# A change to a kernel

A Trainium2 kernel in raw Bass. Each change is traced through the code before it is run; then its result is given, and at the end why.

## The inputs

From the reference program:

~~~python
D_MODEL = 1024
BATCH = 1
SEQ = 256
DEPTH = 2
ATTN_HEADS = 8
HEAD_DIM = 64
ATTN_WIDTH = ATTN_HEADS * HEAD_DIM
LRU_BLOCKS = 8
LRU_BLOCK_W = 64
LRU_WIDTH = LRU_BLOCKS * LRU_BLOCK_W
MIX_WIDTH = ATTN_WIDTH + LRU_WIDTH
IN_COLS = 3 * ATTN_WIDTH + 2 * LRU_WIDTH
DILATED_PAIRS = ((128, 1), (512, 4), (2048, 16))
Q_BLOCK = 128
ROT_DIM = HEAD_DIM // 4
ROPE_THETA = 500000.0
ATTN_SCALE = 1.0 / math.sqrt(HEAD_DIM)
NEG_INF = -1e30
CONV_W = 4
LRU_C = 8.0
D_FF = 3584
N_EXPERTS = 8
TOP_K = 2
N_DENSE = (DEPTH + 1) // 2
N_MOE = DEPTH // 2
RMS_EPS = 1e-6
kernel_name = "hymba_dilated_rglru_moe_trunk"
_drawn_inputs = setup_inputs
def setup_inputs(seed: int = 0) -> dict:
    key = jax.random.key(seed)
    ks = jax.random.split(key, 26)
    f32 = jnp.float32
    def nrm(k, shape, fan_in):
        return jax.random.normal(k, shape, f32) * (fan_in ** -0.5)
    def gain(k, shape):
        return 1.0 + 0.02 * jax.random.normal(k, shape, f32)
    x = jax.random.normal(ks[0], (BATCH, SEQ, D_MODEL), f32)
    offset = jax.random.randint(ks[1], (BATCH, 1), 0, 4096, dtype=jnp.int32)
    positions = (offset + jnp.arange(SEQ, dtype=jnp.int32)[None, :]).astype(jnp.int32)
    u = jax.random.uniform(ks[2], (DEPTH, LRU_WIDTH), f32, 0.9, 0.999)
    a0 = u ** (1.0 / LRU_C)
    lru_lambda = jnp.log(a0) - jnp.log1p(-a0)
    return {
        "x": x,
        "positions": positions,
        "pre_mix_g": gain(ks[3], (DEPTH, D_MODEL)),
        "w_in": nrm(ks[4], (DEPTH, D_MODEL, IN_COLS), D_MODEL),
        "conv_w": nrm(ks[5], (DEPTH, CONV_W, LRU_WIDTH), CONV_W),
        "conv_b": 0.02 * jax.random.normal(ks[6], (DEPTH, LRU_WIDTH), f32),
        "w_rgate": nrm(ks[7], (DEPTH, LRU_BLOCKS, LRU_BLOCK_W, LRU_BLOCK_W), LRU_BLOCK_W),
        "b_rgate": 0.02 * jax.random.normal(ks[8], (DEPTH, LRU_WIDTH), f32),
        "w_igate": nrm(ks[9], (DEPTH, LRU_BLOCKS, LRU_BLOCK_W, LRU_BLOCK_W), LRU_BLOCK_W),
        "b_igate": 0.02 * jax.random.normal(ks[10], (DEPTH, LRU_WIDTH), f32),
        "lru_lambda": lru_lambda,
        "attn_out_g": gain(ks[11], (DEPTH, ATTN_WIDTH)),
        "lru_out_g": gain(ks[12], (DEPTH, LRU_WIDTH)),
        "w_out": nrm(ks[13], (DEPTH, MIX_WIDTH, D_MODEL), MIX_WIDTH),
        "post_mix_g": gain(ks[14], (DEPTH, D_MODEL)),
        "pre_ffn_g": gain(ks[15], (DEPTH, D_MODEL)),
        "post_ffn_g": gain(ks[16], (DEPTH, D_MODEL)),
        "dense_w_gate": nrm(ks[17], (N_DENSE, D_MODEL, D_FF), D_MODEL),
        "dense_w_up": nrm(ks[18], (N_DENSE, D_MODEL, D_FF), D_MODEL),
        "dense_w_down": nrm(ks[19], (N_DENSE, D_FF, D_MODEL), D_FF),
        "router_w": nrm(ks[20], (N_MOE, D_MODEL, N_EXPERTS), D_MODEL),
        "moe_w_gate": nrm(ks[21], (N_MOE, N_EXPERTS, D_MODEL, D_FF), D_MODEL),
        "moe_w_up": nrm(ks[22], (N_MOE, N_EXPERTS, D_MODEL, D_FF), D_MODEL),
        "moe_w_down": nrm(ks[23], (N_MOE, N_EXPERTS, D_FF, D_MODEL), D_FF),
    }
def setup_inputs(seed=0):
    import zlib
    import numpy as np
    out = dict(_drawn_inputs(seed))
    spreads = {}
    factors = {'b_rgate': 8.0, 'b_igate': 8.0}
    for name, (base, spread) in spreads.items():
        noise = np.random.default_rng([zlib.crc32(name.encode()), seed]).standard_normal(out[name].shape)
        drawn = base * np.exp(spread * noise) if base else spread * noise
        out[name] = __import__('jax').numpy.asarray(drawn.astype(out[name].dtype))
    for name, factor in factors.items():
        out[name] = (out[name] * factor).astype(out[name].dtype)
    return out
~~~

## The kernel

This version passes the check below. Parts that the changes do not touch are left out, as marked.

~~~python
from contextlib import ExitStack
import math
import numpy as np
import concourse.bass as bass
from concourse import mybir
F32 = mybir.dt.float32
F32R = mybir.dt.float32r
I32 = mybir.dt.int32
ALU = mybir.AluOpType
ACT = mybir.ActivationFunctionType
AX_X = mybir.AxisListType.X
P = 128
T = 256
TT = T // P
D = 1024
DK = D // P
# ... lines 17 to 29 left out
UCOLS = 2048
HCOLS = UCOLS // 2
RING = 7
AHEAD = 7
FC = UCOLS // DK
NCH = FF // FC
FPC = FC // P
# ... lines 37 to 47 left out
def dense_units():
    order = [("gate", 0), ("up", 0)]
    for c in range(1, NCH):
        order += [("gate", c), ("up", c), ("down", c - 1)]
    return order + [("down", NCH - 1)]
def expert_units():
    def two(kind, c):
        return [(kind, c, 0), (kind, c, 1)]
    order = two("gate", 0) + two("up", 0)
    for c in range(1, ENC):
        order += two("gate", c) + two("up", c) + two("down", c - 1)
    return order + two("down", ENC - 1)
# ... lines 60 to 62 left out
PRE = []
# ... lines 64 to 69 left out
assert NEU % RING == 0 and (2 * NEU) % AHEAD == 0
PRE_AT = {u: n for n, u in enumerate(PRE)}
# ... lines 72 to 75 left out
CONST_COLS = [("ident", P), ("tri", P), ("iota", P), ("mask", T), ("inv_freq", HALF),
              ("first", EXPERTS), ("chunk0", NCAND), ("cand_e", NCAND), ("nth", NEXTRA),
              ("row0", EXPERTS), ("row_gap", EXPERTS), ("last", EXPERTS)]
def columns(table):
    at, out = 0, {}
    for name, n in table:
        out[name] = (at, at + n)
        at += n
    return out, at
PAR, NPAR = columns(PARAM_COLS)
CON, NCON = columns(CONST_COLS)
def constants():
# ... lines 88 to 92 left out
    put("ident", p == np.arange(P)[None, :])
# ... lines 94 to 108 left out
PRE_MIX, ATTN, POST_MIX, PRE_FFN, POST_FFN = range(5)
STATS = [(0, PRE_MIX, _t) for _t in range(TT)]
for _l in range(LAYERS):
    STATS += [(_l, ATTN, _t) for _t in range(TT)]
    STATS += [(_l, w, _t) for _t in range(TT) for w in (POST_MIX, PRE_FFN)]
    STATS += [s for _t in range(TT) for s in ((_l, POST_FFN, _t), (_l + 1, PRE_MIX, _t)) if s[0] < LAYERS]
STAT_AT = {s: n for n, s in enumerate(STATS)}
def stat(layer, which, tt):
    return STAT_AT[layer, which, tt]
def build(nc, x, positions, consts, params, gains, attn_gains, gate_blocks, in_units, out_units,
          dense_gate, dense_up, dense_down, moe_gate, moe_up, moe_down, out):
    with ExitStack() as ctx:
        def sb(name, shape, dt=F32):
            return ctx.enter_context(nc.sbuf_tensor(name, shape, dt))
        def sem(name):
            return ctx.enter_context(nc.semaphore(name))
        ring = sb("ring", [P, RING, UCOLS])
        w_hi = sb("w_hi", [P, AHEAD, HCOLS], F32R)
        w_lo = sb("w_lo", [P, AHEAD, HCOLS], F32R)
# ... lines 128 to 139 left out
        act_hi = sb("act_hi", [P, 4, T], F32R)
        act_lo = sb("act_lo", [P, 4, T], F32R)
# ... lines 142 to 194 left out
        silu = flat(lru_a).rearrange("p (a c) -> p a c", a=2)
        prod = flat(lru_b).rearrange("p (a c) -> p a c", a=2)
# ... lines 197 to 200 left out
        gate_sum = flat(lru_d)[:, 0:FPC * T].rearrange("p (f t) -> p f t", f=FPC)
# ... lines 202 to 204 left out
        q_hi, k_hi = act_hi, act_lo
        q_lo, k_lo = (q_lo0[:, :, :], hT_lo[:, 0:2, :]), (k_lo0[:, :, :], hT_hi[:, 0:2, :])
        psum = ctx.enter_context(nc.psum_tensor("psum", [P, 8, 512], F32))
        ps = [psum[:, i, :] for i in range(8)]
        COMB_BANKS = (2, 3, 6, 7)
        SCORE_BANKS = (0, 4)
# ... lines 211 to 216 left out
        ident = cc("ident")
# ... lines 218 to 226 left out
        lo_ready = sem("lo_ready")
        half_done = sem("half_done")
# ... lines 229 to 265 left out
        probs_ready = sem("probs_ready")
        probs_tr = sem("probs_tr")
        probsT_ready = sem("probsT_ready")
        pv_done = sem("pv_done")
        o_ready = sem("o_ready")
        on_ready = sem("on_ready")
        o_tr = sem("o_tr")
        mixA_hi = sem("mixA_hi")
        mixA_ready = sem("mixA_ready")
        tile0_done = sem("tile0_done")
        x_updated = sem("x_updated")
        gate_copied = sem("gate_copied")
        up_copied = sem("up_copied")
        gate_summed = sem("gate_summed")
# ... lines 280 to 285 stand in the diff
        logitsT_copied = sem("logitsT_copied")
        logits_ready = sem("logits_ready")
        top_diff = sem("top_diff")
        exp_diff = sem("exp_diff")
        mask_ready = sem("mask_ready")
        slots_mm = sem("slots_mm")
        routed = sem("routed")
        pick_ready = sem("pick_ready")
        gathered = sem("gathered")
        rows_zero = sem("rows_zero")
        y_stored = sem("y_stored")
        dest_ready = sem("dest_ready")
        scattered = sem("scattered")
        rows_loaded = sem("rows_loaded")
# ... lines 300 to 322 left out
        def _(sync):
# ... lines 324 to 328 left out
            source = {"gate": dense_gate, "up": dense_up, "down": dense_down}
            for n, (kind, layer, i) in enumerate(PRE):
                if n >= RING:
                    sync.wait_ge(lo_ready, 2 * (n - RING + 1))
# ... lines 333 to 339 left out
            source_e = {"gate": moe_gate, "up": moe_up, "down": moe_down}
            def item_loads(item, expert, final=False):
                for n, (kind, c, i) in enumerate(EXPERT_UNITS):
                    sync.wait_ge(lo_ready, item * (2 * NEU) + 2 * (NPRE + n - RING + 1))
                    sync.dma_start(ring[:, (NPRE + n) % RING, :],
                                   source_e[kind][expert, 2 * c + i]).then_inc(unit_loaded[(NPRE + n) % RING], 16)
                    if (kind, c, i) == ("gate", 4, 0) and not final:
# ... lines 347 to 364 left out
        def _(pool):
            pool.wait_ge(std_ready, stat(0, PRE_FFN, TT - 1) + 1)
            pool.memset(flat(lru_g), 0.0).then_inc(rows_zero, 1)
            pool.wait_ge(std_ready, stat(1, PRE_FFN, TT - 1) + 1)
# ... lines 369 to 383 left out
        def _(pe):
            def product(dst, stationary, moving, start, stop):
                s_hi, s_lo = stationary
                m_hi, m_lo = moving
                pe.matmul(dst, s_hi, m_hi, start=start, stop=False)
                pe.matmul(dst, s_hi, m_lo, start=False, stop=False)
                return pe.matmul(dst, s_lo, m_hi, start=False, stop=stop)
            def warm(n, bank):
                for _ in range(n):
                    pe.matmul(ps[bank], ones[:, :], ones[:, :].unsqueeze(1).to_broadcast([P, 4, P]),
                              start=True, stop=True)
            def half_at(h):
                return w_hi[:, h % AHEAD, :], w_lo[:, h % AHEAD, :]
            def cols(w, lo, n, width):
                return lambda k: tuple(v[:, k * width + lo:k * width + lo + n] for v in w)
            def hT(k, a=0, b=T):
                return hT_hi[:, k, a:b], hT_lo[:, k, a:b]
            def turn_rows_of(n, tt):
                for half in range(2):
                    pe.wait_ge(hn_ready, 2 * (TT * n + tt) + half + 1)
                    for k in range(4):
                        kk = 4 * half + k
# ... lines 406 to 413 stand in the diff
                    pe.wait_ge(consts_loaded, 16)
# ... lines 415 to 420 stand in the diff
                warm(1 + (n == 0), 7)
            def norm_wait(layer, which, half, tt=TT - 1):
                pe.wait_ge(hT_ready, 4 * (2 * layer + (which == PRE_FFN)) + 2 * tt + half + 1)
            def channels(n, bank, layer=None):
                for s in range(2):
                    if layer is not None:
                        norm_wait(layer, PRE_MIX, s)
                    pe.wait_ge(lo_ready, 2 * n + s + 1)
                    for j in range(2):
                        w = cols(half_at(2 * n + s), j * P, P, FC)
                        for k in range(4):
                            mm = product(ps[bank + j][:, 0:T], w(k), hT(4 * s + k),
                                         start=(s == 0 and k == 0), stop=(s == 1 and k == 3))
                    mm.then_inc(half_done, 1)
            def tokens(n, bank, i, halves=(0, 1)):
                for s in halves:
                    pe.wait_ge(lo_ready, 2 * n + s + 1)
                    w = cols(half_at(2 * n + s), 0, EC, EC)
                    for tt in range(TT):
                        for k in range(2):
                            kk = 4 * i + 2 * s + k
                            mm = product(ps[bank + tt], hT(kk, tt * P, (tt + 1) * P), w(k),
                                         start=(kk == 0), stop=(kk == DK - 1))
                    mm.then_inc(half_done, 1)
            def mixer(layer):
                first = PRE_AT[("in", layer, 0)]
                norm_transposes(layer, PRE_MIX)
# ... lines 448 to 466 left out
                def turn_heads(half, bank):
                    pe.wait_ge(rot_ready, TT * (2 * layer + half + 1))
                    pe.wait_ge(qk_evac, 2 * layer + half + 1)
                    for t in range(4):
                        for tt in range(TT):
                            mm = pe.transpose(ps[bank + t // 2][:, (t % 2) * T + tt * P:(t % 2) * T + tt * P + P],
                                              qk[:, tt, half * AW + t * P:half * AW + (t + 1) * P], ident)
                    mm.then_inc(qk_tr, 1)
                def values(n, at, s, tt):
                    if tt == 0:
                        pe.wait_ge(lo_ready, 2 * n + s + 1)
                    w = cols(half_at(2 * n + s), 0, FC, FC)
                    for k in range(4):
                        mm = product(ps[2 + tt][:, at * FC:(at + 1) * FC], hT(4 * s + k, tt * P, (tt + 1) * P), w(k),
                                     start=(s == 0 and k == 0), stop=(s == 1 and k == 3))
                    if tt == TT - 1:
                        mm.then_inc(half_done, 1)
# ... lines 484 to 514 left out
                def turn(h):
# ... lines 516 to 518 left out
                    for b in range(3):
                        mm = pe.transpose(ps[1][:, b * P:(b + 1) * P], probs[:, h % 2, b * P:(b + 1) * P], ident)
# ... lines 521 to 533 left out
                def project(n, s, k, tiles=range(TT)):
                    if 0 in tiles:
                        pe.wait_ge(lo_ready, 2 * n + s + 1)
                    for tt in tiles:
                        for half in range(2):
                            w = cols(half_at(2 * n + s), half * 512, 512, D)(0)
                            mm = product(ps[2 + 2 * tt + half], hT(k, tt * P, (tt + 1) * P), w,
                                         start=(k == LJ), stop=(k == LJ - 1))
                    if TT - 1 in tiles:
                        mm.then_inc(half_done, 1)
# ... lines 544 to 569 left out
                def turn_out(tt):
                    pe.wait_ge(on_ready, TT * layer + tt + 1)
                    for k in range(LJ):
                        mm = pe.transpose(ps[tt][:, k * P:(k + 1) * P], o_at[:, tt, k * P:(k + 1) * P], ident)
# ... lines 574 to 583 left out
            def last_two(n):
                def piece(back, s, tt):
                    c, h = NCH - 1 - back, 2 * (n - back) + s
                    if tt == 0:
                        pe.wait_ge(act_ready, c + 1)
                        pe.wait_ge(lo_ready, h + 1)
                    f = FPC * (c % 2) + s
                    a = (act_hi[:, f, tt * P:(tt + 1) * P], act_lo[:, f, tt * P:(tt + 1) * P])
                    for half in range(2):
                        w = cols(half_at(h), half * 512, 512, D)(0)
                        mm = product(ps[2 + 2 * tt + half], a, w, start=False, stop=(back == 0 and s == 1))
                    return mm
                piece(1, 0, 0)
                piece(1, 1, 0)
                piece(1, 0, 1).then_inc(half_done, 1)
                piece(0, 0, 0)
                piece(0, 1, 0).then_inc(tile0_done, 1)
# ... lines 601 to 614 stand in the diff
                    if (kind, c) == ("down", NCH - 2):
                        continue
                    if (kind, c) == ("down", NCH - 1):
# ... lines 618 to 625 stand in the diff
                            for tt in range(TT):
                                a = (act_hi[:, f, tt * P:(tt + 1) * P], act_lo[:, f, tt * P:(tt + 1) * P])
                                for half in range(2):
                                    w = cols(half_at(2 * n + s), half * 512, 512, D)(0)
                                    mm = product(ps[2 + 2 * tt + half], a, w, start=(c == 0 and s == 0),
                                                 stop=False)
                        else:
                            for f in range(FPC):
                                w = cols(half_at(2 * n + s), f * P, P, FC)
                                for k in range(4):
                                    pe.matmul(ps[bank + f], w(k)[0], hT_both[:, 4 * s + k, :, :].rearrange("p a t -> p (a t)"),
                                              start=(s == 0 and k == 0), stop=False)
                                for k in range(4):
                                    mm = pe.matmul(ps[bank + f][:, 0:T], w(k)[1], hT_hi[:, 4 * s + k, :],
                                                   start=False, stop=(s == 1 and k == 3))
                        mm.then_inc(half_done, 1)
# ... lines 642 to 644 left out
            norm_transposes(1, PRE_FFN)
            for k in range(DK):
                if k % 4 == 0:
                    norm_wait(1, PRE_FFN, k // 4)
                mm = product(ps[4][0:EXPERTS, 0:T], (rw_hi[:, k, :], rw_lo[:, k, :]), hT(k),
# ... lines 650 to 652 left out
            for tt in range(TT):
                mm = pe.transpose(ps[5][:, tt * EXPERTS:(tt + 1) * EXPERTS],
                                  logitsT[0:EXPERTS, tt * P:(tt + 1) * P], ident[0:EXPERTS, 0:EXPERTS])
# ... lines 656 to 662 left out
            def gather(b, bank):
                for k in range(4):
                    for tt in range(TT):
                        mm = pe.matmul(ps[bank][:, k * C:(k + 1) * C],
# ... lines 667 to 669 left out
            def turn_rows(b, bank):
                for k in range(4):
                    mm = pe.transpose(ps[bank][:, k * C:(k + 1) * C], rows_in[:, (4 * b + k) * P:(4 * b + k + 1) * P],
                                      ident)
# ... lines 674 to 681 left out
            def expert_item(item, final):
                def turn_prod(c):
                    pe.wait_ge(prod_ready, item * ENC + (NCH + c + 1))
                    for f in range(ETC):
                        mm = pe.transpose(ps[6][:, f * C:(f + 1) * C], prod[:, c % 2, f * P:(f + 1) * P], ident)
                    mm.then_inc(prod_tr, 1)
                for n, (kind, c, i) in enumerate(EXPERT_UNITS):
                    if (kind, c) == ("gate", 0):
                        pe.wait_ge(tok_ready, item * 2 + (i + 1))
                    if (kind, c, i) == ("up", c, 0) and c >= 1:
                        turn_prod(c - 1)
                    if final and (kind, c, i) == ("down", 0, 1):
                        pe.wait_ge(pick_g_ready, 1)
                        for tt in range(TT):
                            mm = pe.transpose(ps[7][:, tt * P:(tt + 1) * P], pick_g[:, tt, :], ident)
                        mm.then_inc(pick_tr, 1)
                    if (kind, c, i) == ("down", ENC - 2, 1):
# ... lines 699 to 703 left out
                    if kind == "down" and i == 0:
                        pe.wait_ge(act_ready, item * ENC + (NCH + c + 1))
                    if final and (kind, c, i) == ("down", ENC - 1, 1):
                        h = 2 * (NPRE + n)
                        pe.wait_ge(lo_ready, item * (2 * NEU) + (h + 2))
                        for half in range(2):
                            for s in range(2):
                                f, at = 2 + s, slice((c % 2) * P, (c % 2 + 1) * P)
                                mm = product(ps[4 + half], (act_hi[:, f, at], act_lo[:, f, at]),
                                             cols(half_at(h + s), half * 512, 512, D)(0), start=False, stop=(s == 1))
                            if half == 0:
                                mm.then_inc(down0_done, 1)
                        mm.then_inc(half_done, 2)
                        continue
                    for s in range(2):
                        h = 2 * (NPRE + n) + s
                        pe.wait_ge(lo_ready, item * (2 * NEU) + (h + 1))
                        if kind == "down":
                            f = 2 * i + s
                            a = (act_hi[:, f, (c % 2) * P:(c % 2 + 1) * P], act_lo[:, f, (c % 2) * P:(c % 2 + 1) * P])
                            for half in range(2):
                                w = cols(half_at(h), half * 512, 512, D)(0)
                                mm = product(ps[4 + half], a, w, start=(c == 0 and f == 0),
                                             stop=(c == ENC - 1 and f == ETC - 1))
                        else:
                            w = cols(half_at(h), 0, EC, EC)
                            for k in range(2):
                                kk = 4 * i + 2 * s + k
                                mm = product(ps[2 * (c % 2) + (kind == "up")], hT(kk, 0, C), w(k),
                                             start=(kk == 0), stop=(kk == DK - 1))
                        mm.then_inc(half_done, 1)
# ... lines 735 to 739 left out
            for o, bank in enumerate(COMB_BANKS):
# ... lines 741 to 743 left out
                pe.matmul(ps[bank], pick_gT[:, tt * P:(tt + 1) * P],
                          ye[:, half * 512:(half + 1) * 512], start=True, stop=True).then_inc(comb_ready, 1)
        @block.scalar
        def _(act):
# ... lines 748 to 767 left out
            def split_hi(h, item=None):
                n = h // 2
                loaded, done = 16 * (n // RING + 1), h - AHEAD + 1
# ... lines 771 to 774 left out
                if h >= AHEAD:
                    act.wait_ge(half_done, done)
                act.activation(w_hi[:, h % AHEAD, :], ring[:, n % RING, (h % 2) * HCOLS:(h % 2 + 1) * HCOLS],
                               ACT.Copy).then_inc(hi_ready, 1)
            def keep_up(units, halves=AHEAD):
                while split_next[0] < 2 * units + halves:
                    split_hi(split_next[0])
                    split_next[0] += 1
# ... lines 783 to 792 left out
            def sumsq_x(n, tt):
# ... lines 794 to 796 left out
                    act.wait_ge(x_updated, TT * (n - 1) + tt + 1)
                sumsq(stat(n // 2, PRE_FFN if n % 2 else PRE_MIX, tt), xs[:, tt, :])
            def tokens_of(tt):
                return psum[:, 2 + 2 * tt:4 + 2 * tt, :].rearrange("p a b -> p (a b)")
            def norm_hi(n, tt):
                for half in range(2):
                    act.wait_ge(norm_tr, 4 * n + 2 * tt + half + 1)
                    act.activation(hT_hi[:, 4 * half:4 * half + 4, tt * P:(tt + 1) * P],
                                   ps[2 * tt + half].rearrange("p (k c) -> p k c", k=4),
                                   ACT.Copy).then_inc(hT_hi_ready, 1)
            def norm_site(n, layer, which, tile1_halves):
                floors = [epsR[:, layer, tt:tt + 1] if which == POST_MIX else None for tt in range(TT)]
                load_sqrt()
                act.wait_ge(tile0_done, n)
# ... lines 811 to 816 stand in the diff
                norm_hi(n, 0)
                sumsq_x(n, 1)
                norm_hi(n, 1)
            def small_functions():
                act.wait_ge(params_loaded, 16)
                a, b = PAR["router_w"]
                act.activation(rw_hi[:, :, :], par[:, a:b].rearrange("p (k e) -> p k e", k=DK),
                               ACT.Copy).then_inc(rw_hi_ready, 1)
                act.wait_ge(angles_ready, 1)
                act.activation(cs[:, :, :, :], small[:, 2:4, :, :], ACT.Sin).then_inc(cs_ready, 1)
                act.wait_ge(explam_ready, 1)
                act.activation(sp[:, 1, :], sp[:, 0, :], ACT.Exp, scale=-1.0).then_inc(explam_ready, 1)
            act.wait_ge(cleared, 1)
            def mixer(layer):
                first = PRE_AT[("in", layer, 0)]
# ... lines 832 to 841 left out
                for i in range(2):
                    act.wait_ge(half_done, 2 * (first + i + 1))
                    act.activation(u_pad[:, 2 * i:2 * i + 2, TAPS - 1:], psum[:, 2 * i:2 * i + 2, 0:T],
                                   ACT.Copy).then_inc(u_evac, 1)
# ... lines 846 to 848 left out
                for i in range(2):
                    act.wait_ge(half_done, 2 * (first + i + 3))
                    act.activation(lru_g[:, 2 * i:2 * i + 2, :], psum[:, 4 + 2 * i:6 + 2 * i, 0:T],
# ... lines 852 to 854 left out
                for j in range(LJ):
                    act.wait_ge(gates_mm, LJ * layer + j + 1)
                    bank = ps[j]
                    act.activation(lru_a[:, j, :], bank[:, 0:T], ACT.Sigmoid, bias=pc("b_rgate", layer * LJ + j))
                    act.activation(lru_b[:, j, :], bank[:, T:2 * T], ACT.Sigmoid,
# ... lines 860 to 876 left out
                def heads_hi(half, bank):
                    act.wait_ge(qk_tr, 2 * layer + half + 1)
                    for hi, b in ((q_hi, bank), (k_hi, bank + 1)):
                        act.activation(hi[:, 2 * half:2 * half + 2, :], ps[b].rearrange("p (a t) -> p a t", a=2),
                                       ACT.Copy).then_inc(qkT_hi_ready, 1)
                def values_out(half):
                    act.wait_ge(half_done, 2 * (first + 9 + half))
                    d = slice(half * FC, (half + 1) * FC)
                    act.activation(v_at[:, :, d], psum[:, 2:4, d], ACT.Copy).then_inc(v_evac, 1)
# ... lines 886 to 888 left out
                for h in range(HEADS):
# ... lines 890 to 896 left out
                    if h == 1:
                        keep_up(first + 8, AHEAD + 1)
# ... lines 899 to 905 left out
                    if h == 4:
                        keep_up(first + 9, AHEAD + 1)
# ... lines 908 to 915 left out
                for tt in range(TT):
                    act.wait_ge(o_tr, 2 * layer + tt + 1)
                    act.activation(hT_hi[:, 0:LJ, tt * P:(tt + 1) * P], ps[tt].rearrange("p (k c) -> p k c", k=LJ),
                                   ACT.Copy).then_inc(mixA_hi, 1)
                act.wait_ge(on_ready, TT * (layer + 1))
                load_pre_gain(2 * layer + 1)
                keep_up(first + 12)
                norm_site(2 * layer + 1, layer, POST_MIX, 2 * (first + 14))
                load_post_gain(2 * layer + 1)
                if layer + 1 < LAYERS:
                    load_pre_gain(2 * layer + 2)
                keep_up(first + 13)
                keep_up(first + 14)
            mixer(0)
            n0 = PRE_AT[("gate", 0, 0)]
            for n, (kind, c) in enumerate(DENSE_UNITS):
                if (kind, c) == ("gate", 2):
                    act.wait_ge(rows_zero, 1)
                    act.dma_start(x_rows.rearrange("(m c) d -> c m d", c=C),
# ... lines 935 to 946 stand in the diff
                if n + 2 < len(DENSE_UNITS):
# ... lines 948 to 958 stand in the diff
                                   ACT.Copy).then_inc(act_hi_ready, 1)
            norm_site(2, 0, POST_FFN, 2 * (n0 + len(DENSE_UNITS)))
            mixer(1)
            act.wait_ge(top_diff, 1)
            act.activation(top[:, 3, :], top[:, 2, :], ACT.Exp).then_inc(exp_diff, 1)
            def tok_hi(first):
                for b, bank in enumerate((7, 3)):
                    act.wait_ge(gathered, first + (b + 1))
                    act.activation(hT_hi[:, 4 * b:4 * b + 4, 0:C], ps[bank].rearrange("p (k c) -> p k c", k=4),
                                   ACT.Copy).then_inc(tok_hi_ready, 1)
            tok_hi(0)
            act.wait_ge(routed, 1)
            extras = act.value_load(extra_i[0:1, 0:1], min_val=0, max_val=NEXTRA)
            def expert_item(item, final):
                def turned_hi(c):
                    act.wait_ge(prod_tr, item * ENC + (c + 1))
                    act.activation(act_hi[:, :, (c % 2) * P:(c % 2 + 1) * P], ps[6].rearrange("p (f c) -> p f c", f=ETC),
                                   ACT.Copy).then_inc(act_hi_ready, 1)
                for n, (kind, c, i) in enumerate(EXPERT_UNITS):
                    if kind == "up" and i == 1:
                        act.wait_ge(half_done, item * (2 * NEU) + 2 * (NPRE + n + 1))
                        act.activation(silu[:, c % 2, :], ps[2 * (c % 2)], ACT.Silu).then_inc(silu_ready, 1)
                    if kind == "gate" and i == 1 and c >= 1:
                        turned_hi(c - 1)
                    if (kind, c, i) == ("down", ENC - 2, 0):
                        turned_hi(ENC - 1)
                    if final and (kind, c, i) == ("gate", 1, 0):
                        act.wait_ge(y_stored, item * 16 + 32)
                        act.activation(ssq[:, 0:1], eps[:, :], ACT.Copy).then_inc(y_all, 1)
                    if final and (kind, c, i) == ("down", 0, 1):
                        act.wait_ge(pick_tr, 1)
                        act.activation(pick_gT, ps[7][:, 0:T], ACT.Copy).then_inc(pick_gT_ready, 1)
                    if not final and (kind, c, i) == ("down", ENC - 1, 0):
                        tok_hi(item * 2 + 2)
                    if (kind, c, i) == ("down", ENC - 1, 1):
                        if final:
                            act.wait_ge(down0_done, 1)
                            act.activation(ye[:, 0:512], ps[4], ACT.Copy).then_inc(ye0_ready, 1)
                        else:
                            act.wait_ge(half_done, item * (2 * NEU) + 2 * (NPRE + NEU))
                            act.wait_ge(y_stored, item * 16 + 32)
                            act.activation(ye, psum[:, 4:6, :].rearrange("p a b -> p (a b)"),
                                           ACT.Copy).then_inc(ye_ready, 1)
                            act.wait_ge(ye_ready, item + 1)
                            act.dma_start(y_items[item], ye).then_inc(y_stored, 16)
                    for s in range(2):
                        h = 2 * (NPRE + n) + s + AHEAD
# ... lines 1006 to 1015 left out
        def _(dve):
# ... lines 1017 to 1022 left out
            def split_lo(h, item=None):
                ready = h + 1 if item is None else item * (2 * NEU) + (h + 1)
                dve.wait_ge(hi_ready, ready)
                dve.tensor_tensor(w_lo[:, h % AHEAD, :],
                                  ring[:, (h // 2) % RING, (h % 2) * HCOLS:(h % 2 + 1) * HCOLS],
                                  w_hi[:, h % AHEAD, :].bitcast(F32), ALU.subtract).then_inc(lo_ready, 1)
            def keep_up(units, halves=AHEAD):
                while split_next[0] < 2 * units + halves:
                    split_lo(split_next[0])
                    split_next[0] += 1
            def minus(dst, value, hi):
                return dve.tensor_tensor(dst, value, hi.bitcast(F32), ALU.subtract)
# ... lines 1035 to 1061 left out
            def router_lo():
                dve.wait_ge(rw_hi_ready, 1)
                a, b = PAR["router_w"]
                minus(rw_lo[:, :, :], par[:, a:b].rearrange("p (k e) -> p k e", k=DK), rw_hi[:, :, :])
# ... lines 1066 to 1091 left out
            def normalise(n, tt):
                r = stat(n // 2, PRE_FFN if n % 2 else PRE_MIX, tt)
# ... lines 1094 to 1101 left out
            def norm_lo(n, tt):
                for half in range(2):
                    dve.wait_ge(hT_hi_ready, 4 * n + 2 * tt + half + 1)
                    minus(hT_lo[:, 4 * half:4 * half + 4, tt * P:(tt + 1) * P],
                          ps[2 * tt + half].rearrange("p (k c) -> p k c", k=4),
                          hT_hi[:, 4 * half:4 * half + 4, tt * P:(tt + 1) * P]).then_inc(hT_ready, 1)
            def weighted(layer, which, tt):
                if tt == 0:
                    dve.wait_ge(gain_loaded, 16 * (2 * layer + (which == POST_FFN) + 1))
                dve.wait_ge(sumsq_ready, stat(layer, which, tt) + 1)
                link(dve.tensor_tensor(hn[:, tt, :], from_banks(tt), gain[:, 1, :], ALU.mult))
            def update(layer, which, tt):
                r = stat(layer, which, tt)
                factor(r)
                dve.scalar_tensor_tensor(out=xs[:, tt, :], in0=hn[:, tt, :], scalar=rstd[:, r:r + 1],
                                         in1=xs[:, tt, :], op0=ALU.mult, op1=ALU.add).then_inc(x_updated, 1)
# ... lines 1118 to 1123 stand in the diff
                norm_lo(n, 0)
                normalise(n, 1)
                norm_lo(n, 1)
            def from_banks(tt):
                return psum[:, 2 + 2 * tt:4 + 2 * tt, :].rearrange("p a b -> p (a b)")
            def rotate(layer, half, tt):
                heads = qk[:, tt, half * AW:(half + 1) * AW].rearrange("p (h d) -> p h d", d=DH)
                rot = rot_at[:, tt, :, :, :]
                t1, t2 = heads[:, :, 0:HALF], heads[:, :, HALF:ROT]
                sin = cs[:, 0, tt, :].unsqueeze(1).to_broadcast([P, HEADS, HALF])
                cos = cs[:, 1, tt, :].unsqueeze(1).to_broadcast([P, HEADS, HALF])
                if half + tt > 0:
                    dve.wait_ge(rot_ready, TT * (2 * layer + half) + tt)
                dve.tensor_tensor(rot[:, 0, :, :], t1, cos, ALU.mult)
# ... lines 1138 to 1142 left out
            def mixer(layer):
                first = PRE_AT[("in", layer, 0)]
# ... lines 1145 to 1178 left out
                def heads_in(half):
                    dve.wait_ge(half_done, 2 * (first + 6 + 2 * half))
                    dve.tensor_copy(qk[:, :, half * AW:(half + 1) * AW],
                                    psum[:, 4 + 2 * half:6 + 2 * half, :]).then_inc(qk_evac, 1)
                    dve.wait_ge(qk_evac, 2 * layer + half + 1)
                def heads_lo(half, bank):
                    for i, (hi, lo, b) in enumerate(((q_hi, q_lo, bank), (k_hi, k_lo, bank + 1))):
                        t = slice(2 * half, 2 * half + 2)
                        dve.wait_ge(qkT_hi_ready, 4 * layer + 2 * half + i + 1)
                        minus(lo[half], ps[b].rearrange("p (a t) -> p a t", a=2), hi[:, t, :]).then_inc(qkT_ready, 1)
# ... lines 1189 to 1216 left out
                def mask_head(h):
# ... lines 1218 to 1220 left out
                    bank = ps[SCORE_BANKS[h % 2]]
                    for tt, c, of_mask in ((0, slice(0, P), cc("mask", P, T)), (1, slice(P, 3 * P), cc("mask"))):
                        ins = dve.tensor_tensor_reduce(masked[:, h % 2, c], bank[:, c], of_mask, -SCALE, -3 * SCALE * NEG,
# ... lines 1224 to 1230 left out
                for h in range(HEADS + 1):
# ... lines 1232 to 1234 left out
                    if h == 1:
                        dve.wait_ge(half_done, 2 * (first + 9) + 1)
# ... lines 1237 to 1247 left out
                    if h == 3:
                        keep_up(first + 8, AHEAD + 1)
                    if h == 4:
                        keep_up(first + 9)
                    if h == 5:
                        keep_up(first + 9, AHEAD + 1)
# ... lines 1254 to 1266 left out
                    if tt == 0:
                        dve.wait_ge(attn_g_loaded, 16 * (layer + 1))
                    dve.scalar_tensor_tensor(out=o_at[:, tt, :], in0=o_at[:, tt, :], scalar=rstd[:, r:r + 1],
                                             in1=attn_g, op0=ALU.mult, op1=ALU.mult).then_inc(on_ready, 1)
                for tt in range(TT):
                    dve.wait_ge(mixA_hi, 2 * layer + tt + 1)
                    minus(hT_lo[:, 0:LJ, tt * P:(tt + 1) * P], ps[tt].rearrange("p (k c) -> p k c", k=LJ),
                          hT_hi[:, 0:LJ, tt * P:(tt + 1) * P]).then_inc(mixA_ready, 1)
                keep_up(first + 11)
                keep_up(first + 12)
                norm_site(2 * layer + 1, layer, POST_MIX)
                if layer + 1 < LAYERS:
                    keep_up(first + 13)
                    keep_up(first + 14)
# ... lines 1281 to 1292 stand in the diff
                if n + 2 < len(DENSE_UNITS):
# ... lines 1294 to 1300 stand in the diff
            norm_site(2, 0, POST_FFN)
            mixer(1)
            dve.wait_ge(logitsT_ready, 1)
            dve.tensor_copy(logitsT[0:EXPERTS, :], ps[4][0:EXPERTS, 0:T]).then_inc(logitsT_copied, 1)
            dve.wait_ge(logits_ready, 1)
            logits = ps[5][:, 0:TT * EXPERTS].rearrange("p (t e) -> p t e", t=TT)
            def col(i):
                return top[:, i, :].unsqueeze(2).to_broadcast([P, TT, EXPERTS])
            def one_hot(logits, best, dst):
                link(dve.tensor_reduce(top[:, best, :], logits, AX_X, ALU.max))
                for tt in range(TT):
                    ins = dve.scalar_tensor_tensor(out=lg[:, 4, tt, :], in0=logits[:, tt, :],
                                                   scalar=top[:, best, tt:tt + 1], in1=cc("first"),
                                                   op0=ALU.is_equal, op1=ALU.mult)
# ... lines 1315 to 1334 left out
            def tok_lo(first):
                for b, bank in enumerate((7, 3)):
                    dve.wait_ge(tok_hi_ready, first + (b + 1))
                    minus(hT_lo[:, 4 * b:4 * b + 4, 0:C], ps[bank].rearrange("p (k c) -> p k c", k=4),
# ... lines 1339 to 1379 left out
            def expert_item(item, final):
                def turned_lo(c):
                    dve.wait_ge(act_hi_ready, item * ENC + (NCH + c + 1))
                    minus(act_lo[:, :, (c % 2) * P:(c % 2 + 1) * P], ps[6].rearrange("p (f c) -> p f c", f=ETC),
                          act_hi[:, :, (c % 2) * P:(c % 2 + 1) * P]).then_inc(act_ready, 1)
                for n, (kind, c, i) in enumerate(EXPERT_UNITS):
                    if kind == "up" and i == 1:
                        dve.wait_ge(silu_ready, item * ENC + (NCH + c + 1))
                        dve.tensor_tensor(prod[:, c % 2, :], silu[:, c % 2, :], ps[2 * (c % 2) + 1],
                                          ALU.mult).then_inc(prod_ready, 1)
                    if kind == "gate" and i == 1 and c >= 1:
                        turned_lo(c - 1)
                    if (kind, c, i) == ("down", ENC - 2, 0):
                        turned_lo(ENC - 1)
                    if final and (kind, c, i) == ("gate", 1, 0):
                        last_picks()
                    if final and kind == "gate" and (c == 3 or c == 5) and i == 0:
                        paired(c == 5)
                    if not final and (kind, c, i) == ("down", ENC - 1, 0):
                        tok_lo(item * 2 + 2)
                    if final and (kind, c, i) == ("down", ENC - 1, 1):
                        dve.wait_ge(half_done, item * (2 * NEU) + 2 * (NPRE + NEU))
                        dve.tensor_copy(ye[:, 512:1024], ps[5]).then_inc(ye1_ready, 1)
                    for s in range(2):
                        h = 2 * (NPRE + n) + s + AHEAD
# ... lines 1405 to 1424 left out
            for o, bank in enumerate(COMB_BANKS):
# ... lines 1426 to 1428 left out
                dve.tensor_tensor(dst, dst, ps[bank], ALU.add).then_inc(comb_added, 1)
# ... lines 1430 to 1438 left out
def kernel(**inputs):
# ... lines 1440 to 1449 left out
    def columns_in_units(w):
        n, _, cols = w.shape
        return keep(w.reshape(n, DK, P, cols // FC, FC).transpose(0, 3, 2, 1, 4).reshape(n, cols // FC, P, UCOLS))
# ... lines 1453 to 1455 left out
    def columns_in_half_units(w):
        n, _, cols = w.shape
        w = w.reshape(n, 2, 4, P, cols // EC, EC).transpose(0, 4, 1, 3, 2, 5)
        return keep(w.reshape(n, 2 * cols // EC, P, UCOLS))
# ... lines 1460 to 1489 left out
~~~

## The check

Each version is built for the chip and then run in the instruction-level simulator with its race detector on. The run must end, and the outputs must be finite and agree with the reference within bounds. A version can fail by a data race, a semaphore race, a deadlock, NaN or inf, wrong values, a read of memory that it has not written, or a refusal by the build. The simulator fills memory that was never written with NaN and refuses most reads of bytes that still belong to an earlier tile.

## Change 1, to the kernel above

~~~diff
--- before.py
+++ after.py
@@ -280,6 +280,7 @@
         silu_ready = sem("silu_ready")
         prod_ready = sem("prod_ready")
         prod_tr = sem("prod_tr")
+        prod0_tr = sem("prod0_tr")
         act_hi_ready = sem("act_hi_ready")
         act_ready = sem("act_ready")
         logitsT_ready = sem("logitsT_ready")
@@ -406,8 +407,7 @@
                         mm = pe.transpose(ps[2 * tt + half][:, k * P:(k + 1) * P],
                                           hn[:, tt, kk * P:(kk + 1) * P], ident)
                     mm.then_inc(norm_tr, 1)
-            def norm_transposes(layer, which):
-                n = 2 * layer + (which == PRE_FFN)
+            def norm_head(n):
                 if n == 0:
                     pe.wait_ge(cleared, 2)
                     warm(5, 6)
@@ -415,6 +415,9 @@
                 else:
                     warm(3, 6)
                 turn_rows_of(n, 0)
+            def norm_transposes(layer, which):
+                n = 2 * layer + (which == PRE_FFN)
+                norm_head(n)
                 if n > 0:
                     warm(4, 7)
                 turn_rows_of(n, 1)
@@ -601,14 +604,45 @@
                 piece(1, 1, 1).then_inc(half_done, 1)
                 piece(0, 0, 1).then_inc(half_done, 1)
                 piece(0, 1, 1).then_inc(half_done, 1)
+            def first_chunk():
+                n0 = PRE_AT[("gate", 0, 0)]
+                norm_head(1)
+                for tt in range(TT):
+                    for h in range(4):
+                        if h < 2:
+                            norm_wait(0, PRE_FFN, h, tt)
+                        if tt == 0:
+                            if h == 3:
+                                turn_rows_of(1, 1)
+                            pe.wait_ge(lo_ready, 2 * n0 + h + 1)
+                        s, bank = h % 2, (0 if h < 2 else 6)
+                        w = cols(half_at(2 * n0 + h), 0, FC, FC)
+                        for k in range(4):
+                            mm = product(ps[bank + tt][:, 0:FC], hT(4 * s + k, tt * P, (tt + 1) * P), w(k),
+                                         start=(s == 0 and k == 0), stop=(s == 1 and k == 3))
+                        if tt == TT - 1:
+                            mm.then_inc(half_done, 1)
+            def turn_first_chunk():
+                pe.wait_ge(prod_ready, 1)
+                for f in range(FPC):
+                    for tt in range(TT):
+                        at = f * T + tt * P
+                        mm = pe.transpose(ps[2][:, at:at + P], prod[:, 0, tt * FC + f * P:tt * FC + (f + 1) * P], ident)
+                mm.then_inc(prod0_tr, 1)
             def dense():
-                norm_transposes(0, PRE_FFN)
+                first_chunk()
                 for n, (kind, c) in enumerate(DENSE_UNITS):
+                    if c == 0 and kind != "down":
+                        continue
                     n += PRE_AT[("gate", 0, 0)]
                     bank = 6 if kind == "up" else 0
-                    if kind == "gate" and c >= 1:
-                        pe.wait_ge(gate_summed, c)
-                    if kind == "up" and c >= 1:
+                    if kind == "gate" and c == 1:
+                        pe.wait_ge(silu_ready, 1)
+                    if kind == "gate" and c >= 2:
+                        pe.wait_ge(gate_summed, c - 1)
+                    if kind == "up" and c == 1:
+                        turn_first_chunk()
+                    if kind == "up":
                         pe.wait_ge(prod_ready, c)
                     if kind == "down" and c < NCH - 2:
                         pe.wait_ge(act_ready, c + 1)
@@ -618,8 +652,6 @@
                         last_two(n)
                         continue
                     for s in range(2):
-                        if (kind, c) == ("gate", 0):
-                            norm_wait(0, PRE_FFN, s)
                         pe.wait_ge(lo_ready, 2 * n + s + 1)
                         if kind == "down":
                             f = FPC * (c % 2) + s
@@ -811,6 +843,8 @@
                 if which == POST_MIX:
                     act.wait_ge(epsR_ready, layer + 1)
                 sumsq(stat(layer, which, 0), tokens_of(0), floor=floors[0])
+                if which == POST_MIX:
+                    keep_up(PRE_AT["in", layer, 0] + 12, AHEAD + 1)
                 sumsq_x(n, 0)
                 act.wait_ge(half_done, tile1_halves)
                 sumsq(stat(layer, which, 1), tokens_of(1), floor=floors[1])
@@ -935,12 +969,19 @@
                                   flat(lru_g).unsqueeze(1).to_broadcast([P, NITEM + 1, D])).then_inc(y_stored, 16)
                     act.dma_start(y_rows[(EXPERTS - 1) * C:, :].rearrange("(m c) d -> c m d", c=C),
                                   flat(lru_g).unsqueeze(1).to_broadcast([P, NEXTRA + 1, D])).then_inc(y_stored, 16)
-                if kind == "gate":
+                if (kind, c) == ("gate", 0):
+                    act.wait_ge(half_done, 2 * (n0 + 1))
+                    act.activation(silu[:, 0, :].rearrange("p (t f) -> p t f", t=TT), psum[:, 0:2, 0:FC],
+                                   ACT.Silu).then_inc(silu_ready, 1)
+                if kind == "gate" and c >= 1:
                     act.wait_ge(half_done, 2 * (n0 + n + 1))
-                    if c >= 1:
-                        act.wait_ge(silu_ready, c)
+                    act.wait_ge(silu_ready, c)
                     act.activation(gate_sum, psum[:, 0:2, T:2 * T], ACT.Copy).then_inc(gate_copied, 1)
-                if kind == "up":
+                if (kind, c) == ("gate", 1):
+                    act.wait_ge(prod0_tr, 1)
+                    act.activation(act_hi[:, 0:FPC, :], ps[2].rearrange("p (f t) -> p f t", f=FPC),
+                                   ACT.Copy).then_inc(act_hi_ready, 1)
+                if kind == "up" and c >= 1:
                     act.wait_ge(half_done, 2 * (n0 + n + 1))
                     act.activation(prod[:, c % 2, :].rearrange("p (f t) -> p f t", f=FPC), psum[:, 6:8, T:2 * T],
                                    ACT.Copy).then_inc(up_copied, 1)
@@ -948,11 +989,11 @@
                     keep_up(n0 + n + 1)
                 elif n + 2 == len(DENSE_UNITS):
                     keep_up(n0 + n, AHEAD + 1)
-                if kind == "gate":
-                    act.wait_ge(gate_summed, c + 1)
+                if kind == "gate" and c >= 1:
+                    act.wait_ge(gate_summed, c)
                     act.activation(silu[:, c % 2, :].rearrange("p (f t) -> p f t", f=FPC), gate_sum,
                                    ACT.Silu).then_inc(silu_ready, 1)
-                if kind == "up":
+                if kind == "up" and c >= 1:
                     act.wait_ge(prod_ready, c + 1)
                     act.activation(act_hi[:, FPC * (c % 2):FPC * (c % 2 + 1), :],
                                    prod[:, c % 2, :].rearrange("p (f t) -> p f t", f=FPC),
@@ -1118,6 +1159,8 @@
             def norm_site(n, layer, which):
                 weighted(layer, which, 0)
                 update(layer, which, 0)
+                if which == POST_MIX:
+                    keep_up(PRE_AT["in", layer, 0] + 12, AHEAD + 1)
                 normalise(n, 0)
                 weighted(layer, which, 1)
                 update(layer, which, 1)
@@ -1281,12 +1324,22 @@
             mixer(0)
             n0 = PRE_AT[("gate", 0, 0)]
             for n, (kind, c) in enumerate(DENSE_UNITS):
-                if kind == "gate":
-                    dve.wait_ge(gate_copied, c + 1)
+                if (kind, c) == ("up", 0):
+                    dve.wait_ge(half_done, 2 * (n0 + 2))
+                    dve.wait_ge(silu_ready, 1)
+                    dve.tensor_tensor(prod[:, 0, :].rearrange("p (t f) -> p t f", t=TT),
+                                      silu[:, 0, :].rearrange("p (t f) -> p t f", t=TT), psum[:, 6:8, 0:FC],
+                                      ALU.mult).then_inc(prod_ready, 1)
+                if kind == "gate" and c >= 1:
+                    dve.wait_ge(gate_copied, c)
                     dve.tensor_tensor(gate_sum, gate_sum, psum[:, 0:2, 0:T], ALU.add).then_inc(gate_summed, 1)
-                if kind == "up":
+                if (kind, c) == ("gate", 1):
+                    dve.wait_ge(act_hi_ready, 1)
+                    minus(act_lo[:, 0:FPC, :], ps[2].rearrange("p (f t) -> p f t", f=FPC),
+                          act_hi[:, 0:FPC, :]).then_inc(act_ready, 1)
+                if kind == "up" and c >= 1:
                     two = [v[:, c % 2, :].rearrange("p (f t) -> p f t", f=FPC) for v in (prod, silu)]
-                    dve.wait_ge(up_copied, c + 1)
+                    dve.wait_ge(up_copied, c)
                     link(dve.tensor_tensor(two[0], two[0], psum[:, 6:8, 0:T], ALU.add))
                     dve.wait_ge(silu_ready, c + 1)
                     dve.tensor_tensor(two[0], two[0], two[1], ALU.mult).then_inc(prod_ready, 1)
@@ -1294,7 +1347,7 @@
                     keep_up(n0 + n + 1)
                 elif n + 2 == len(DENSE_UNITS):
                     keep_up(n0 + n, AHEAD + 1)
-                if kind == "up":
+                if kind == "up" and c >= 1:
                     f = slice(FPC * (c % 2), FPC * (c % 2 + 1))
                     dve.wait_ge(act_hi_ready, c + 1)
                     minus(act_lo[:, f, :], two[0], act_hi[:, f, :]).then_inc(act_ready, 1)
~~~

### Trace

1. Hunks in order.
 - A semaphore `prod0_tr` is added.
 - PE: `norm_transposes` is split. `norm_head(n)` holds the warm-up and `turn_rows_of(n, 0)`.
 - PE: `first_chunk` computes gate 0 and up 0 with tokens on partitions, into banks 0/1 and 6/7, columns 0:256. It touches `half_done`, `lo_ready` and `hT_ready`, and through `turn_rows_of` also `hn_ready` and `norm_tr`.
 - PE: `turn_first_chunk` transposes `prod[:, 0, :]` into bank 2. The waits of `dense` are renumbered, and the gate 0 `norm_wait` goes.
 - ACT: `norm_site` gains `keep_up(..., AHEAD + 1)` for POST_MIX. Gate 0 gets a direct Silu, gate 1 fills `act_hi` from bank 2, and the other branches narrow to c >= 1.
 - DVE: the same `keep_up` is added, a direct product for up 0, `act_lo` for chunk 0 at gate 1, and waits renumbered.

2. Constants. FC = 2048/8 = 256, FF = 3584 gives NCH = 14, and FPC = 2. A mixer has 10 input units and 4 output units, which agrees with `norm_site(..., 2 * (first + 14))`. So n0 = 14 and the first chunk's halves are 28 to 31. They sit in slots 0 to 3 of `w_hi`.

3. Does half 31 exist before PE needs it in tile 0? `keep_up(first + 12)` stops after half 30. The new call runs while `split_next < 24 + 8 = 32`, so it adds half 31. `split_hi(31)` waits `half_done >= 25`, the end of unit 12's first half on both tiles. ACT reaches this after `tile0_done`, and PE's remaining work is tile 1 of the output units. In `project` the `lo_ready` wait stands only under `if 0 in tiles`, so printed code gives tile 1 no wait on the new split. The order of those calls is in left-out lines. The old code already waited for `half_done` 28 inside `norm_site`, with no split after half 30. On DVE, `split_lo(31)` waits `hi_ready` 32, which ACT reaches after `sumsq(stat(..., 0))`. DVE's `update(…, 0)` comes before its `keep_up`, so ACT's `sumsq_x(n, 0)` is fed. There is no cycle.

4. Does layer 1 run into the expert units? With first = 56 the call raises the count from 143 to 144, so half 143 is added. That is unit 71, second half. Half 142 of the same unit was already split before `norm_site`, so the load is available. The wait is `half_done` 137, reached as in layer 0. Later `keep_up` calls are while-loops and skip what is done.

5. `first_chunk`, tile 0. `norm_head(1)` writes banks 0 and 1 after `hn_ready` 5 and 6.
 - h = 0 waits `hT_ready` 4+0+0+1 = 5, and h = 1 waits 6. `norm_lo` has then read bank 0, and `norm_hi` before it, so writing `ps[0][:, 0:256]` is ordered.
 - h = 2 writes bank 6, last touched by `warm(3, 6)` on the same engine.
 - Before h = 3, `turn_rows_of(1, 1)` waits `hn_ready` 7 and 8 and writes banks 2 and 3.
 
 Are tile 0's projection sums in banks 2 and 3 already read? `weighted(layer, which, 0)` precedes `normalise(n, 1)` on DVE and itself waits for ACT's `sumsq_ready`. Yes.

6. Can that wait in the middle deadlock? `hn_ready` 7 needs DVE `normalise(1, 1)`, which follows `norm_lo(1, 0)` and needs ACT's `sumsq_x(n, 1)`. ACT runs it after `norm_hi(n, 0)`, which needs only `norm_tr` 5 and 6 from `norm_head`. Neither needs a first-chunk half finished. The open group in bank 6 is undisturbed, since the transposes use banks 2 and 3. The Trainium skill's PSUM page confines a start's clearing to its own bank, and no other start falls in bank 6 there.

7. Tile 1. h = 0 waits `hT_ready` 7 and h = 1 waits 8. Bank 1 was freed by value 6. h = 2, 3 write bank 7. `half_done` is raised once per half here only: 29, 30, 31, 32, the same four as before. Holding the four slots through tile 0 delays split 35 (needs 29), which PE does not need for the chunk. Weight slices `k*256 : k*256+256` match the layout used by `values`. Stationary is [128,128] and moving [128,256].

8. Gate 0 and up 0 consumers. ACT waits `half_done` 30 and reads banks 0:2 columns 0:256, a [128,2,256] view, into `silu[:, 0, :]` with 512 columns. PE is then on bank 7 or later at `pe.wait_ge(silu_ready, 1)`, which protects banks 0 and 1. DVE waits `half_done` 32 and `silu_ready` 1, then multiplies. Only one tensor input is in PSUM, which is legal. PE's `wait_ge(prod_ready, 1)` protects banks 6 and 7 from up 1.

9. Turn. `prod` holds column tt*256 + f*128 with token on partition. The transpose lands at f*256 + tt*128, so bank 2 reads as (f, t), which is what `act_hi[:, 0:2, :]` expects. Is bank 2 free? Its norm transposes were read before `hT_ready` 7, waited by PE. Afterwards down 0 writes it with start and waits `act_ready` 1, set by DVE's `minus`, which follows ACT's `act_hi_ready` 1. Both readers are covered. ACT and DVE read it one after the other.

10. Does ACT's `prod0_tr` wait at gate 1 close a loop? PE needs gate 1's halves 32 and 33 and then `prod_ready` 1. DVE issues that product at n = 1. After `keep_up(n0 + 2)` ACT and DVE have split through half 38, also covering up 1 (34, 35). ACT raises `gate_copied` before waiting `prod0_tr`; DVE adds, then waits `act_hi_ready`. No loop.

11. Counts. c = 1: `gate_copied` 1, DVE waits 1, `gate_summed` 1, ACT waits 1, `silu_ready` 2. DVE at up 1 waits `up_copied` 1 and `silu_ready` 2, then `prod_ready` 2. c = 7: gate 7 on PE waits `gate_summed` 6, set after gate 6's sums were read; up 7 waits `prod_ready` 7. c = 13: `gate_copied` 13, `silu_ready` 14, `prod_ready` 14, `act_hi_ready` 14, `act_ready` 14. `last_two` waits at most `act_ready` 14, and the experts' bases `NCH + c + 1` still hold.

12. Reuse of buffers. Up 2 has ACT overwrite `prod[:, 0]`; the PE transposes were awaited through `prod0_tr`. DVE reads `prod[:, 0]` for no later purpose, because `act_lo` came from bank 2. Gate 2 overwrites `silu[:, 0]` after `gate_summed` 2, which DVE raises after the product. `gate_sum` keeps its `silu_ready` guard. The aliases `lru_a` and `lru_b` are first written after `half_done` 30 and 32, no earlier than the mixer's end; their other aliases are in left-out lines.

13. Weighing. No printed line gives a fault. The riskiest new access is PE's use of bank 2 for the turned product between the norm transposes and down 0; `norm_wait(0, PRE_FFN, h, tt)` closes the front and `pe.wait_ge(act_ready, c + 1)` the back. The tightest count is half 31, closed by `AHEAD + 1`. What remains is the unseen projection order. The forecast is that the version passes.

Verdict before the run: it passes the check (chance of passing: 90 in 100).

### Result

The version passed the check.

## Why change 1 passed

A near version deadlocked:

~~~text
DeadlockException: Deadlock detected!
simulate(): machine quiescent with 15 timeline(s) still parked — deadlock:
  Core 0: ACT waits for PE, PE waits for DVE, DVE waits for ACT.
  The program has branches, so an instruction said to be still to come may never run.
  Core 0: ACT is stuck at I-5816 (Activation, kernel.py:836): norm_tr (Sem123) is 6 and must be >= 7. PE I-1720 (Matmult, kernel.py:407) would add 1
~~~

From that version to this one:

~~~diff
--- before.py
+++ after.py
@@ -613,7 +613,7 @@
                             norm_wait(0, PRE_FFN, h, tt)
                         if tt == 0:
-                            pe.wait_ge(lo_ready, 2 * n0 + h + 1)
                             if h == 3:
                                 turn_rows_of(1, 1)
+                            pe.wait_ge(lo_ready, 2 * n0 + h + 1)
                         s, bank = h % 2, (0 if h < 2 else 6)
                         w = cols(half_at(2 * n0 + h), 0, FC, FC)
@@ -844,4 +844,6 @@
                     act.wait_ge(epsR_ready, layer + 1)
                 sumsq(stat(layer, which, 0), tokens_of(0), floor=floors[0])
+                if which == POST_MIX:
+                    keep_up(PRE_AT["in", layer, 0] + 12, AHEAD + 1)
                 sumsq_x(n, 0)
                 act.wait_ge(half_done, tile1_halves)
@@ -1158,4 +1160,6 @@
                 weighted(layer, which, 0)
                 update(layer, which, 0)
+                if which == POST_MIX:
+                    keep_up(PRE_AT["in", layer, 0] + 12, AHEAD + 1)
                 normalise(n, 0)
                 weighted(layer, which, 1)
~~~

The place most easily broken is unit 15's second half, half 31, which `first_chunk` uses in tile 0 at h = 3.

In the near version, `pe.wait_ge(lo_ready, 2 * n0 + h + 1)` asks for 32 before `turn_rows_of(1, 1)`. `keep_up(first + 12)` stops at 2*12 + 7 = 31 halves, 0 to 30. Half 31 came only with `keep_up(first + 13)`, after `norm_site`. The message shows ACT with `norm_tr` at 6, needing 7. That is `norm_hi(1, 1)`, half 0: 4 + 2 + 0 + 1. PE's `turn_rows_of` would add it. PE is likely parked at `lo_ready` 32. DVE is likely in `norm_lo(1, 1)` at `hT_hi_ready` 7, which ACT raises.

Now the transposes come before the wait, so PE's wait for `lo_ready` 32 no longer holds `norm_tr` 7 and 8 back. Also, `keep_up(PRE_AT["in", layer, 0] + 12, AHEAD + 1)` on ACT and DVE splits half 31 inside `norm_site`, where the split itself needs no more from PE than `half_done` 25. By the code, either the move or the pair of calls alone breaks this cycle (not run).

The rule, from the code and the message: each engine's stream runs in order, so a wait must not precede the work that its own satisfier needs.

On a chip. No chip run of this version is shown, and a pass in the simulator leaves that open.

The trace in hindsight. Steps 3 and 6 decided it. Step 3 counts half 31 into the split before PE needs it. Step 6 shows that, of this norm's transposes, `hn_ready` 7 needs only those behind `norm_tr` 5 and 6, and no half of the first chunk finished.

Recounted: 32 halves after the new call, `half_done` 25, `half_done` 137 for half 143, `hT_ready` 5 to 8, and 14 for the last `act_ready`.

Step 3 leaned on the unprinted order of the `project` calls, and step 12 on unprinted aliases. The run settles both for the simulator. Step 13 ranked bank 2 as the riskiest access, though it also named half 31 as the tightest count. Step 6 did not trace the opposite order, a `lo_ready` 32 wait ahead of the transposes, which is what the near version ran into.

To carry over. When a product is moved in between a norm's two tiles of transposes, count the last split half that each engine has issued by then. Check that no weight wait stands ahead of a transpose which the splitting engines must see before they issue that half.
